# A change to a kernel

A Trainium2 kernel in raw Bass for eight cores. Each change is traced through the code before it is run; then its result is given, and at the end why.

## The inputs

From the reference program:

~~~python
D_MODEL = 1024
BATCH = 1
SEQ = 16384
DEPTH = 1
DEC_BATCH = 8
DEC_SEQ = 32
PAST_LEN = 4096
CHUNK = 64
MIX_WIDTH = D_MODEL
CONV_WIDTH = MIX_WIDTH // 2
CONV_HEADS = 8
CONV_K = 3
CONV_HIST = CONV_K - 1
POOL_WIDTH = MIX_WIDTH - CONV_WIDTH
POOL_WINDOWS = (2, 4, 8, 16)
POOL_GROUPS = len(POOL_WINDOWS)
POOL_GROUP = POOL_WIDTH // POOL_GROUPS
POOL_HIST = max(POOL_WINDOWS) - 1
IN_COLS = 3 * CONV_WIDTH + POOL_WIDTH
D_FF = 4 * D_MODEL
PLE_DIM = 256
EPS = 1e-6
kernel_name = "hybrid_conv_pool_streaming_encoder_step"
def setup_inputs(seed: int = 0) -> dict:
    key = jax.random.key(seed)
    ks = jax.random.split(key, 24)
    f32 = jnp.float32
    nrm = lambda k, s, sc: jax.random.normal(k, s, f32) * sc
    gain = lambda k, s: 1.0 + 0.05 * jax.random.normal(k, s, f32)
    return {
        "x_prompt": nrm(ks[0], (BATCH, SEQ, D_MODEL), 1.0),
        "x_sample": nrm(ks[1], (DEC_BATCH, DEC_SEQ, D_MODEL), 1.0),
        "state_conv": nrm(ks[2], (DEPTH, DEC_BATCH, CONV_HIST, CONV_WIDTH), 1.0),
        "state_pool": nrm(ks[3], (DEPTH, DEC_BATCH, POOL_HIST, POOL_WIDTH), 1.0),
        "p_prompt": nrm(ks[4], (DEPTH, BATCH, SEQ, PLE_DIM), 1.0),
        "p_sample": nrm(ks[5], (DEPTH, DEC_BATCH, DEC_SEQ, PLE_DIM), 1.0),
        "g_mix": gain(ks[6], (DEPTH, D_MODEL)),
        "w_in": nrm(ks[7], (DEPTH, D_MODEL, IN_COLS), D_MODEL ** -0.5),
        "w_conv": nrm(ks[8], (DEPTH, CONV_K, CONV_WIDTH), CONV_K ** -0.5),
        "w_pool": nrm(ks[9], (DEPTH, POOL_GROUPS, POOL_GROUP, POOL_GROUP), POOL_GROUP ** -0.5),
        "pool_scale": gain(ks[10], (DEPTH, POOL_WIDTH)),
        "w_out": nrm(ks[11], (DEPTH, MIX_WIDTH, D_MODEL), MIX_WIDTH ** -0.5),
        "g_mlp": gain(ks[12], (DEPTH, D_MODEL)),
        "w_up": nrm(ks[13], (DEPTH, D_MODEL, D_FF), D_MODEL ** -0.5),
        "w_down": nrm(ks[14], (DEPTH, D_FF, D_MODEL), D_FF ** -0.5),
        "g_ple": gain(ks[15], (DEPTH, D_MODEL)),
        "w_ple": nrm(ks[16], (DEPTH, PLE_DIM, D_MODEL), PLE_DIM ** -0.5),
        "w_ple_gate": nrm(ks[17], (DEPTH, D_MODEL, D_MODEL), D_MODEL ** -0.5),
        "g_final": gain(ks[18], (D_MODEL,)),
    }
~~~

## The kernel

This version passes the check below. Parts that the changes do not touch are left out, as marked.

~~~python
import contextlib
import numpy as np
import concourse.bass as bass
import concourse.mybir as mybir
from concourse.bass_utils import run_bass_kernel_spmd
F32 = mybir.dt.float32
BF16 = mybir.dt.bfloat16
AF = mybir.ActivationFunctionType
ALU = mybir.AluOpType
NCORES = 8
D = 1024
KD = 8
NPT = 2048
NSAMP = 32
NTOK = NPT + NSAMP
NHALO = 16
NT = 5
TS = (416, 416, 416, 416, 416)
OFF = tuple(sum(TS[:t]) for t in range(NT + 1))
assert OFF[NT] == NTOK
TW0 = TS[0] + NHALO
TM = max(TS)
L = NT - 1
LASTP = TS[L] - NSAMP
DFF = 4096
NB = 8
FB = DFF // NB
NI4 = D // 256
EPS = 1e-6
WINDOWS = (2, 4, 8, 16)
ARENA_BYTES = 212736
ZORDER = [("u", 0), ("u", 1), ("u", 2), ("u", 3), ("v", 0), ("v", 1), ("c", 0), ("c", 1), ("b", 0), ("b", 1),
          ("v", 2), ("v", 3), ("c", 2), ("c", 3), ("b", 2), ("b", 3)]
ZBASE = {"b": 0, "c": 512, "v": 1024, "u": 1536}
CHUNK_COLS = tuple(ZBASE[kind] + 128 * c for kind, c in ZORDER[::2])
NCST = 16 + 64 + 68 + 32
TREE_ON_POOL = (
# ... lines 38 to 43 left out
TREE_S_ON_POOL = {(0, 0), (2, 0), (2, 1), (2, 2), (3, 0), (3, 1), (3, 2), (3, 3)}
MS = (352, 352, 344, 344, 344, 344)
NM = len(MS)
MO = tuple(sum(MS[:m]) for m in range(NM + 1))
MM = max(MS)
PAIRS = NM // 2
assert MO[NM] == NTOK
NORMS = ((0, 0), (1, 0), (2, 0), (3, 0), (4, 0), (0, 1), (1, 1), (2, 1), (3, 1), (4, 1), (5, 1),
         (0, 2), (1, 2), (0, 3), (1, 3), (2, 2), (3, 2), (2, 3), (4, 2), (5, 2), (3, 3), (4, 3))
NI = {tg: m for m, tg in enumerate(NORMS)}
SECOND = {(5, 2), (4, 3)}
BEFORE = {m: max(i for i in range(m) if (NORMS[i] in SECOND) == (tg in SECOND)) if tg not in ((0, 0), (5, 2)) else 0 for tg, m in NI.items()}
GATES_IN = ((), (0, 1), (2,))
GATES_AT = 14
LM = NM - 1
UPS = [(p, c, h) for p in range(PAIRS) for ss in ([(0, 1), *((q,) for q in range(2, 8))] if p == 0 else [(q,) for q in range(8)])
       for h in range(2) for q in ss for c in range(4 * q, 4 * q + 4)]
UI = {u: i for i, u in enumerate(UPS)}
UPP = len(UPS) // PAIRS
M1, M2, M6, M5, M7, M3, M4 = range(7)
DORD = [(i, j) for i in range(D // 256) for j in range(7)]
DORD.remove((1, M1))
DORD.insert(2, (1, M1))
DI = {ij: n for n, ij in enumerate(DORD)}
XDONE = 28 * PAIRS
class Seen:
    def __init__(self, h):
        self.h, self.top = h, {}
    def wait_ge(self, sem, n):
        if self.top.get(sem, 0) < n:
            self.top[sem] = n
            self.h.wait_ge(sem, n)
class Bump:
    def __init__(self, base, limit):
        self.p = base
        self.limit = limit
    def take(self, nbytes):
        nbytes = (nbytes + 31) // 32 * 32
        o = self.p
        self.p += nbytes
        assert self.p <= self.limit, ("SBUF arena overflow", self.p, self.limit)
        return o
class Ctx:
    pass
def build_program():
    nc = bass.Bass("TRN2", target_bir_lowering=False)
    stack = contextlib.ExitStack()
    def din(name, shape):
        return nc.dram_tensor(name, list(shape), F32, kind="ExternalInput").ap()
    def dout(name, shape):
        return nc.dram_tensor(name, list(shape), F32, kind="ExternalOutput").ap()
    def sem(name):
        return stack.enter_context(nc.semaphore(name))
# ... lines 97 to 105 left out
    arena = stack.enter_context(nc.sbuf_tensor("arena", [128, ARENA_BYTES // 4], F32))
    PS = [stack.enter_context(nc.psum_tensor("ps%d" % i, [128, 512], F32)) for i in range(8)]
    ACCB = 6
    def vf32(off, n):
        return arena[:, off // 4: off // 4 + n]
    def vbf(off, n):
        return arena[:, off // 4: off // 4 + n // 2].bitcast(BF16)
    per = Bump(0, ARENA_BYTES)
    W = [TW0] + list(TS[1:])
    X = vf32(per.take(KD * (NHALO + NTOK) * 4), KD * (NHALO + NTOK)).rearrange("p (k n) -> p k n", k=KD)
# ... lines 116 to 120 left out
    ones = vf32(per.take(512), 128)
    epsb = vf32(per.take(64), 16)
    RT = [vf32(per.take(TW0 * 4), TW0) for _ in range(4)]
    RM = [vf32(per.take(MM * 4), MM) for _ in range(4)]
# ... lines 125 to 127 left out
    RING = [vbf(win_o + 8192 * q, 4096) for q in range(4)]
    BT = 2 * 16 * MM
    T_o = per.take(6656 + 2 * KD * TW0)
    HA_o = (T_o + 6656, T_o)
    HZ = [vbf(HA_o[i], KD * W[i]).rearrange("p (k n) -> p k n", k=KD) for i in range(2)]
    SQ_o = per.take(KD * TM * 4)
    TMP = [vf32(per.take(MM * 4), MM) for _ in range(6)]
    assert per.p >= T_o + 3 * BT
    U_o = per.p
    def hm(m):
        return vbf(T_o + m % 2 * 2 * KD * MM, KD * MS[m]).rearrange("p (k n) -> p k n", k=KD)
    r = Bump(U_o, ARENA_BYTES)
    mix1_o = r.take(2 * KD * TM)
    CP, CS = Ctx(), Ctx()
    def piece(k, size, dt=4):
        o = r.take(k * size * dt)
        return (vf32(o, k * size) if dt == 4 else vbf(o, k * size)).rearrange("p (k n) -> p k n", k=k)
    CP.n, CS.n = TM, NSAMP
    CP.dT = piece(4, TM, 2)
    wpl = vbf(r.take(1024), 512).rearrange("p (g n) -> p g n", g=4)
    r.p = max(r.p, U_o + BT)
    CP.S, CP.vS, CP.acc, CP.U, CP.hcv = piece(2, TM + 15), piece(2, TM + 2), piece(2, TM), piece(4, TM + 15), piece(4, TM + 2)
    n = NSAMP
    CS.S, CS.vS, CS.U, CS.hcv, CS.acc, CS.dT = piece(2, n + 15), piece(2, n + 2), piece(4, n + 15), piece(4, n + 2), piece(2, n), piece(4, n, 2)
    for i, c in enumerate((CP, CS)):
        c.so = vf32(so_o[i], 68).rearrange("p (c n) -> p c n", c=4)
    mix0_o = r.take(2 * KD * TM)
    MIX = [vbf(o, KD * TM).rearrange("p (k n) -> p k n", k=KD) for o in (mix0_o, mix1_o)]
    wout = vbf(r.take(16384), 8192).rearrange("p (h k n) -> p h k n", h=2, k=KD)
# ... lines 157 to 159 left out
    NS = [vbf(N_o + 4096 * i, 2048).rearrange("p (k n) -> p k n", k=16) for i in range(2)]
    wple = vbf(q.take(4096), 2048).rearrange("p (k n) -> p k n", k=2)
    PT = [vbf(q.take(4 * MM), 2 * MM).rearrange("p (k n) -> p k n", k=2) for _ in range(2)]
    R3 = [vf32(q.take(MM * 4), MM) for _ in range(2)]
    FH = [F_o[key] + 16 * MM for key in ((0, 0), (1, 0), (0, 1), (1, 1))]
    WG = [[vbf(o, 2048).rearrange("p (c k n) -> p c k n", c=2, k=KD) for o in os_] for os_ in (FH, [win_o + 4096 * i for i in range(4)])]
    TMG = [vf32(o + 4096, MM) for o in FH]
    def units(off, p):
        return vbf(off, 16 * MS[2 * p]).rearrange("p (k n) -> p k n", k=16)
    def FB_(p, par, half):
        return units(F_o[par, half], p)
    def TB(p, j):
        return FB_(p, 0, 1) if j == 3 else units(T_o + BT * {2: 0, 1: 1, 4: 2}[j], p)
    g = Bump(U_o, U_o + 4 * BT)
    HG = [vbf(o, KD * MM).rearrange("p (k n) -> p k n", k=KD) for o in (N_o, SQ_o, N_o, T_o, T_o + 2 * KD * MM, N_o)]
    SQA = vf32(SQ_o, KD * TM)
    SQ = SQA[:, 0:7 * TW0].rearrange("p (k n) -> p k n", k=7)
    SQB = vf32(g.take(KD * TM * 4), KD * TM)
    PT.append(vbf(g.take(4 * MM), 2 * MM).rearrange("p (k n) -> p k n", k=2))
    TMG_LAST = [vf32(g.take(MM * 4), MM) for _ in range(6)]
    def xt_(t, full=False):
        return X[:, :, 0 if full and t == 0 else NHALO + OFF[t]:NHALO + OFF[t] + TS[t]]
    def xs(t, k, full=False):
        return xt_(t, full)[:, k, :]
    def xm(m, k):
        return X[:, k, NHALO + MO[m]:NHALO + MO[m] + MS[m]]
    def xm4(m, half):
        return X[:, 4 * half:4 * half + 4, NHALO + MO[m]:NHALO + MO[m] + MS[m]]
    def width(t, g):
        return MS[t] if g else W[t]
    def tmg(m, d):
        b = TMG if m <= GATES_IN[2][-1] else TMG_LAST
        return b[(8 * m + d) % len(b)][:, 0:MS[m]], len(b)
    def scale_at(t, g):
        if g == 0:
            return RT[2 * (t % 2)]
        if g == 1:
            return RM[t % 4]
        if g == 2:
            return RT[t % 4]
        return R3[t % 2]
    def hg(m):
        return HG[m][:, :, 0:MS[m]]
    def sq_at(t, g):
        return SQB if (t, g) in SECOND else SQA
    cst_in, wpl_in, ple_in = sem("cst_in"), sem("wpl_in"), sem("ple_in")
    gate_in = [sem("gate_in%d" % i) for i in range(4)]
# ... lines 207 to 214 left out
    z_mm = {kind: sem("z_mm_" + kind) for kind in "uvcb"}
    pm_mm, o_mm, n_mm, u_mm, d_mm, g_mm = (sem(s + "_mm") for s in ("pm", "o", "n", "u", "d", "g"))
    sq0, sq0v, sq0a = sem("sq0"), sem("sq0v"), sem("sq0a")
    sq, nadd, nsum = sem("sq"), [sem("nadd0"), sem("nadd1")], sem("nsum")
    ln, scale, scale2 = sem("ln"), sem("scale"), sem("scale2")
    xg = [sem("xg%d" % t) for t in range(NT)]
    z_ev = {kind: sem("z_ev_" + kind) for kind in "uvcb"}
    tree, diff, fix, tap0, taps, acc, keep_u, keep_c, pm_ev = (
        sem(s) for s in ("tree", "diff", "fix", "tap0", "taps", "acc", "keep_u", "keep_c", "pm_ev"))
    z_ev_s = {kind: sem("zs_ev_" + kind) for kind in "uvcb"}
    tree_s, diff_s, tap0_s, taps_s, acc_s = (sem(s + "_s") for s in ("tree", "diff", "tap0", "taps", "acc"))
    so_done, so_done_s = sem("so_done"), sem("so_done_s")
    o_ev = sem("o_ev")
    h_done, relu, f_done, d_ev = sem("h_done"), sem("relu"), sem("f_done"), sem("d_ev")
    t_sum = [None] + [sem("t_sum%d" % j) for j in range(1, 5)]
    s_sum = [None] + [sem("s_sum%d" % j) for j in range(1, 5)]
    gh_done, g_sig, g_mul, x_ev = sem("gh_done"), sem("g_sig"), sem("g_mul"), sem("x_ev")
    y_sc, y_done = sem("y_sc"), sem("y_done")
    fsq, fsqp, fsqd, exp_table, fin_ps, fin_sb = (sem(s) for s in ("fsq", "fsqp", "fsqd", "exp_table", "fin_ps", "fin_sb"))
    yv, yp, ya = sem("yv"), sem("yp"), sem("ya")
    ya_4, sb_4, yp_4 = sem("ya_4"), sem("sb_4"), sem("yp_4")
    BANK = {}
    def nth(p, i, j):
        return 28 * p + DI[i, j] + 1
    def tree_at(c, k):
        return c * (c + 1) // 2 + k
    def taken(kind, t, c):
        return [(z_ev[kind], 4 * t + c + 1)] + ([(z_ev_s[kind], c + 1)] if t == L else [])
    def tensor(h):
        pe = Seen(h)
        busy, kept, rot = [[] for _ in range(8)], {ACCB, ACCB + 1}, [0]
        def bank(name, evicted):
            while rot[0] % 8 in kept:
                rot[0] += 1
            b = rot[0] % 8
            rot[0] += 1
            for s, n in busy[b]:
                pe.wait_ge(s, n)
            busy[b] = evicted
            BANK[name] = b
            return PS[b]
        def z(t, i):
            kind, c = ZORDER[i]
            ps = bank(("z", t, kind, c), taken(kind, t, c))
            pe.wait_ge(win_in[i // 2], 16)
            for k in range(KD):
                pe.wait_ge(xg[t], k + 1 if (t, i) == (0, 0) else KD)
                m = h.matmul(ps[:, 0:W[t]], lhsT=win[:, i // 2, k, i % 2 * 128:i % 2 * 128 + 128], rhs=HZ[t % 2][:, k, 0:W[t]],
                             start=(k == 0), stop=(k == 7))
            m.then_inc(z_mm[kind], 1)
        def pm(t, c):
            ps = bank(("pm", t, c), [(pm_ev, 4 * t + c + 1)])
            pe.wait_ge(wpl_in, 16)
            pe.wait_ge(diff, 4 * t + c + 1)
            if t == 0:
                pe.wait_ge(fix, 2 * c + 2)
            n = LASTP if t == L else TS[t]
            m = h.matmul(ps[:, 0:n], lhsT=wpl[:, c, :], rhs=CP.dT[:, c, 0:n], start=True, stop=True)
            if t == L:
                pe.wait_ge(diff_s, c + 1)
                m = h.matmul(ps[:, LASTP:TS[t]], lhsT=wpl[:, c, :], rhs=CS.dT[:, c, :], start=True, stop=True)
            m.then_inc(pm_mm, 1)
        def o(t, d):
            ps = bank(("o", t, d), [(o_ev, 8 * t + d + 1)])
            pe.wait_ge(wout_in[d // 4], 16)
            pe.wait_ge(pm_ev, 4 * t + 4)
            pe.wait_ge(z_ev["b"], 4 * t + 4)
            if t == L:
                pe.wait_ge(z_ev_s["b"], 4)
            for i, k in enumerate((4, 5, 6, 7, 0, 1, 2, 3)):
                m = h.matmul(ps[:, 0:TS[t]], lhsT=wout[:, d // 4, k, (d % 4) * 128:(d % 4) * 128 + 128], rhs=MIX[t % 2][:, k, 0:TS[t]],
                             start=(i == 0), stop=(i == 7))
            m.then_inc(o_mm, 1)
        def total(t, g):
            m, n = NI[t, g], width(t, g)
            ps = bank(("n", t, g), [(y_done, 8 * t + 8)] if g == 3 else [(gh_done, KD * (t + 1))] if g == 2 and t >= 4 else [(ln, m + 1)])
            pe.wait_ge(ones_set, 1)
            pe.wait_ge(nsum, m)
            h.matmul(ps[:, 0:n], lhsT=ones, rhs=scale_at(t, g)[:, 0:n], start=True, stop=True).then_inc(n_mm, 1)
        def up(u):
            p, c, half = UPS[u]
            m, n = 2 * p + half, 16 * p + c // 4
            ps = bank(("u", u), [(relu, u + 1)])
            pe.wait_ge(ring_in[n % 4], 16 * (n // 4 + 1))
            w = RING[n % 4].rearrange("p (k n) -> p k n", k=KD)
            for k in range(KD):
                pe.wait_ge(h_done, KD * m + k + 1)
                mm = h.matmul(ps[:, 0:MS[m]], lhsT=w[:, k, c % 4 * 128:c % 4 * 128 + 128], rhs=hm(m)[:, k, :], start=(k == 0), stop=(k == 7))
            mm.then_inc(u_mm, 1)
        def product(p, i, j):
# ... lines 305 to 313 left out
            if j == M1:
                pe.wait_ge(ring_in[ev % 4], 16 * (ev // 4 + 1))
                w, f = wa[:, :, 0:128], FB_(p, 0, 0)
            elif j == M2:
                pe.wait_ge(ring_in[(ev + 1) % 4], 16 * (ev // 4 + 1))
                w, f = wb[:, :, 0:128], FB_(p, 1, 0)
            elif j == M6:
                pe.wait_ge(s_sum[2], 4 * p + i + 1)
                w, f = NS[1], TB(p, 2)
            elif j == M5:
                pe.wait_ge(s_sum[1], 4 * p + i + 1)
                w, f = wa[:, :, 128:256], TB(p, 1)
            elif j == M7:
                pe.wait_ge(s_sum[3], 4 * p + i + 1)
                w, f = NS[0], TB(p, 3)
            elif j == M3:
                pe.wait_ge(s_sum[4], 4 * p + i + 1)
                pe.wait_ge(f_done, UPP * (p + 1))
# ... lines 332 to 334 left out
            for k in range(16):
                if j in (M1, M2):
                    pe.wait_ge(f_done, UI[p, 2 * k + (j == M2), 0] + 1)
                elif j != M3:
                    pe.wait_ge(t_sum[{M6: 2, M5: 1, M7: 3, M4: 4}[j]], 4 * p + k // 4 + 1)
                mm = h.matmul(ps[:, 0:n], lhsT=w[:, k, :], rhs=f[:, k, :], start=(first and k == 0), stop=(k == 15), skip_group_check=not first)
            mm.then_inc(d_mm, 1)
        def embed(m, d):
            ps = bank(("e", m, d), [(x_ev if m == LM and d >= 6 else g_mul, 8 * m + d + 1)])
            pe.wait_ge(ple_in, 16)
            pe.wait_ge(p_in[m], 16)
            for k in range(2):
                h.matmul(ps[:, 0:MS[m]], lhsT=wple[:, k, d * 128:(d + 1) * 128], rhs=PT[2 if m == LM else m % 2][:, k, 0:MS[m]], start=(k == 0), stop=(k == 1))
        def gate(m, d):
            embed(m, d)
            ps = bank(("g", m, d), [(g_sig, 8 * m + d + 1)])
            at = [p for p in range(PAIRS) if m in GATES_IN[p]]
            pe.wait_ge(gate_in[d // 2], 16 * (at[0] if at else PAIRS))
            w = WG[0 if at else 1][d // 2]
            for k in range(KD):
                pe.wait_ge(gh_done, KD * m + k + 1)
                mm = h.matmul(ps[:, 0:MS[m]], lhsT=w[:, d % 2, k, :], rhs=hg(m)[:, k, :], start=(k == 0), stop=(k == 7))
            mm.then_inc(g_mm, 1)
        def quarter(ps, q):
            a = (0, 2, 4, 6)[q]
            pe.wait_ge(ones_set, 1)
            pe.wait_ge(sq0a, q + 1)
            m = h.matmul(ps[:, 0:TW0], lhsT=ones, rhs=SQ[:, a, :], start=(q == 0), stop=(q == 3))
            if q == 3:
                m.then_inc(n_mm, 1)
        def warm(k, times):
            pe.wait_ge(xg[0], k + 1)
            for _ in range(times):
                h.matmul(PS[ACCB + 1][:, 0:TS[0]], lhsT=HZ[0][:, k, 0:128], rhs=HZ[0][:, k, 0:TS[0]], start=True, stop=True)
        ps = bank(("n", 0, 0), [(ln, 1)])
# ... lines 370 to 434 left out
                product(p, i, j)
        for m in (3, 4, 5):
            for d in range(KD):
                gate(m, d)
                if (m, d) in ((3, 3), (4, 3)):
                    total(m + 1, 2)
                    kept.add(BANK["n", m + 1, 2])
                if m >= 4 and d == 1:
                    kept.discard(BANK["n", m, 2])
                if m == 5 and d == 7:
                    kept.discard(BANK["n", 3, 3])
                if m >= 4 and d == 6:
                    total(m - 1, 3)
                    kept.add(BANK["n", m - 1, 3])
        ps = bank(("n", LM, 3), [])
        for k in range(KD):
            if k in (0, 1, 2, 6):
                pe.wait_ge(fsq, (1, 2, 3, 0, 0, 0, 4)[k])
            elif k == 7:
                pe.wait_ge(fsqd, 1)
            else:
                pe.wait_ge(fsqp, k - 2)
            m = h.matmul(ps[:, 0:MS[LM]], lhsT=ones, rhs=SQA[:, k * TM:k * TM + MS[LM]], start=(k == 0), stop=(k == 7))
        m.then_inc(n_mm, 1)
    def adder(e, h, t, g, half, part):
        m, n, sqs = NI[t, g], width(t, g), sq_at(t, g)
        base = 4 * half * TM
        if part < 2:
            w = (2 * n, n)[part]
            e.wait_ge(sq, 2 * m - 1 + half)
            e.wait_ge(nadd[half], 2 * (m - 1) + part)
            h.tensor_tensor(out=sqs[:, base:base + w], in0=sqs[:, base:base + w], in1=sqs[:, base + w:base + 2 * w], op=ALU.add).then_inc(nadd[half], 1)
            return
        e.wait_ge(nadd[0], 2 * m)
        e.wait_ge(nadd[1], 2 * m)
        if g == 0 and t >= 2:
            e.wait_ge(acc, 4 * (t - 1))
        if g == 1 and t >= 4:
            e.wait_ge(h_done, KD * (t - 3))
        if g == 2:
            e.wait_ge(z_ev["b"], 4 * NT)
            e.wait_ge(z_ev_s["b"], 4)
            e.wait_ge(gh_done, KD * (t - 3) if t >= 4 else 0)
        if g == 3 and t < 2:
            e.wait_ge(o_mm, 8 * NT)
        if g == 3 and t >= 2:
            e.wait_ge(scale, NI[t - 2, 3] + 1)
        h.tensor_tensor(out=scale_at(t, g)[:, 0:n], in0=sqs[:, 0:n], in1=sqs[:, 4 * TM:4 * TM + n], op=ALU.add).then_inc(nsum, 1)
    def tree_add(e, h, t, c, k, sample=False):
        C, done, dif, uev = (CS, tree_s, diff_s, z_ev_s["u"]) if sample else (CP, tree, diff, z_ev["u"])
# ... lines 485 to 499 left out
    def vector(h):
        v = Seen(h)
        def ev(t, kind, c, sample=False):
            C, N = (CS, NSAMP) if sample else (CP, LASTP if t == L else TS[t])
# ... lines 504 to 511 left out
            if kind == "u":
# ... lines 513 to 515 left out
                i = h.tensor_tensor(out=C.U[:, c, 15 - lead:15 + N], in0=src, in1=rt[:, z0 - lead:z0 + N], op=ALU.mult)
            elif kind == "v":
                v.wait_ge(scale2, t + 1)
                v.wait_ge(done["c"], (0 if sample else 4 * t) + c - 1)
                i = h.tensor_tensor(out=C.vS[:, slot, 2 - lead:2 + N], in0=src, in1=r2[:, z0 - lead:z0 + N], op=ALU.mult)
            elif kind == "c":
                v.wait_ge(done["v"], (0 if sample else 4 * t) + c + 1)
                if t and not sample:
# ... lines 524 to 530 left out
        def dif(t, c, sample=False):
            C, n = (CS, NSAMP) if sample else (CP, LASTP if t == L else TS[t])
            v.wait_ge(tree_s if sample else tree, (0 if sample else 10 * t) + tree_at(c, c) + 1)
            if t and not sample:
                v.wait_ge(pm_mm, 4 * (t - 1) + c + 1)
            h.scalar_tensor_tensor(out=C.dT[:, c, 0:n], in0=C.S[:, c % 2, 15:15 + n], scalar=1.0 / WINDOWS[c], in1=C.U[:, c, 15:15 + n],
                                   op0=ALU.mult, op1=ALU.subtract).then_inc(diff_s if sample else diff, 1)
# ... lines 538 to 552 left out
        def add(t, c, k, sample=False):
            if (c, k) not in (TREE_S_ON_POOL if sample else TREE_ON_POOL[t]):
                tree_add(v, h, t, c, k, sample)
        def o_add(t, d):
            v.wait_ge(o_mm, 8 * t + d + 1)
            h.tensor_tensor(out=xs(t, d), in0=xs(t, d), in1=PS[BANK["o", t, d]][:, 0:TS[t]], op=ALU.add).then_inc(o_ev, 1)
        def state_out(C, n, which, done):
            v.wait_ge(z_ev_s["c"] if C is CS else z_ev["c"], 4 if C is CS else 4 * NT)
            h.tensor_copy(out=C.so[:, :, 0:2], in_=C.hcv[:, :, n:n + 2]).then_inc(done, 1)
        def state_out2(C, n, done):
            v.wait_ge(z_ev_s["u"] if C is CS else z_ev["u"], 4 if C is CS else 4 * NT)
            v.wait_ge(done, 1)
            h.tensor_copy(out=C.so[:, :, 2:17], in_=C.U[:, :, n:n + 15]).then_inc(done, 1)
        def xh(m, k):
            p = m // 2
            v.wait_ge(scale, NI[m, 1] + 1)
            v.wait_ge(o_ev, 8 * (m if p == 0 else 3 if p == 1 else 4) + (8 if p else k + 1))
            if p == 0:
                v.wait_ge(z_mm["b"], 4 * (L + m))
            else:
                v.wait_ge(d_mm, nth(p - 1, NI4 - 1, M6))
            h.scalar_tensor_tensor(out=hm(m)[:, k, :], in0=xm(m, k), scalar=gcol[:, 1, k:k + 1], in1=RM[m % 4][:, 0:MS[m]],
                                   op0=ALU.mult, op1=ALU.mult).then_inc(h_done, 1)
        def up_relu(u):
            n = MS[2 * UPS[u][0]]
            v.wait_ge(u_mm, u + 1)
            v.wait_ge(f_done, u - 5)
            h.tensor_scalar_max(out=TMP[u % 6][:, 0:n], in0=PS[BANK["u", u]][:, 0:n], scalar1=0.0).then_inc(relu, 1)
        def hidden_sum(p, j, q):
# ... lines 582 to 589 left out
            else:
                v.wait_ge(t_sum[2], 4 * p + q + 1)
                v.wait_ge(nsum, NI[((5, 1), (1, 3), (2, 3))[p]])
                a, b = FB_(p, 1, 1) if j == 1 else FB_(p, 1, 0), TB(p, 2)
            h.tensor_tensor(out=TB(p, j)[:, ks, :], in0=a[:, ks, :], in1=b[:, ks, :], op=ALU.add if j == 2 else ALU.subtract).then_inc(t_sum[j], 1)
# ... lines 595 to 621 left out
        def d_add(p, i, j):
            n = MS[2 * p]
            v.wait_ge(d_mm, nth(p, i, j))
            v.wait_ge(o_ev, 8 * NT)
            if j in (M2, M7, M3):
                v.wait_ge(d_ev, nth(p, i, {M2: M1, M7: M5, M3: M6}[j]))
            x = xm(2 * p + (j in (M6, M5, M7, M3)), 2 * i + (j in (M5, M7, M4)))
            ps = PS[BANK[{M2: "a", M5: "c", M3: "c"}.get(j, "b"), p, i]][:, 0:n]
            h.tensor_tensor(out=x, in0=x, in1=ps, op=ALU.add).then_inc(d_ev, 1)
        def gh(m, k):
            v.wait_ge(scale, NI[m, 2] + 1)
            v.wait_ge(d_ev, 28 * (m // 2 + 1))
            v.wait_ge(d_mm, nth(m // 2, NI4 - 1, M7) if m < 3 else nth(PAIRS - 1, NI4 - 1, M6 if m < 5 else M7))
            h.scalar_tensor_tensor(out=hg(m)[:, k, :], in0=xm(m, k), scalar=gcol[:, 2, k:k + 1], in1=(PS[BANK["n", m, 2]] if m >= 4 else scale_at(m, 2))[:, 0:MS[m]],
                                   op0=ALU.mult, op1=ALU.mult).then_inc(gh_done, 1)
        def g_prod(m, d):
            v.wait_ge(g_sig, 8 * m + d + 1)
            ps, sig = PS[BANK["e", m, d]][:, 0:MS[m]], tmg(m, d)[0]
            h.tensor_tensor(out=ps if m == LM and d >= 6 else sig, in0=ps, in1=sig, op=ALU.mult).then_inc(g_mul, 1)
        def y(m, k):
            v.wait_ge(scale, NI[m, 3] + 1)
            h.scalar_tensor_tensor(out=xm(m, k), in0=xm(m, k), scalar=gcol[:, 3, k:k + 1], in1=PS[BANK["n", m, 3]][:, 0:MS[m]],
                                   op0=ALU.mult, op1=ALU.mult).then_inc(y_done, 1)
        h.memset(epsb, EPS).then_inc(eps_set, 1)
        h.memset(ones, 1.0 / D).then_inc(ones_set, 1)
        v.wait_ge(cst_in, 16)
        h.tensor_copy(out=CS.U[:, :, 0:15], in_=sthist[:, :, 2:17]).then_inc(hist_set, 1)
# ... lines 649 to 877 left out
        for p in range(PAIRS):
            for u in range(8 if p == 0 else 0, UPP):
                up_relu(UPP * p + u)
                if GATES_IN[p]:
                    m, two = 2 * p - 2, len(GATES_IN[p]) == 2
                    if 9 <= u < 13 or (two and 17 <= u < 21):
                        for k in range(2):
                            gh(m + (u >= 17), 2 * (u - (17 if u >= 17 else 9)) + k)
                    if u in (2, 6):
                        adder(v, h, m + (u == 6), 2, 0, 0)
                        adder(v, h, m + (u == 6), 2, 0, 1)
                    if u in (3, 7):
                        adder(v, h, m + (u == 7), 2, 1, 0)
                        adder(v, h, m + (u == 7), 2, 1, 1)
                        adder(v, h, m + (u == 7), 2, 0, 2)
                    g = u - GATES_AT - 1
                    if 0 <= g < 8 * len(GATES_IN[p]):
                        g_prod(m + g // 8, g % 8)
                    if u == 34 or (two and u == 39):
                        adder(v, h, m + (u == 39), 3, 0, 0)
                        adder(v, h, m + (u == 39), 3, 0, 1)
                    if u == 35 or (two and u == 40):
                        adder(v, h, m + (u == 40), 3, 1, 0)
                        adder(v, h, m + (u == 40), 3, 1, 1)
                        adder(v, h, m + (u == 40), 3, 0, 2)
                    if 40 < u < 45 or (two and 45 <= u < 49):
                        for k in range(2):
# ... lines 905 to 917 left out
            for i, j in DORD:
# ... lines 919 to 941 left out
                if i == NI4 - 1 and j in (M6, M5, M7, M3, M4):
                    for q in {M6: range(3), M5: range(3, 7), M7: range(7, 10), M3: range(10, 13), M4: range(13, 16)}[j]:
                        if last_pair:
                            if q < 8:
                                gh(3, q)
                        else:
                            xh(2 * p + 2 + q // 8, q % 8)
        for half, part in ((0, 0), (0, 1), (1, 0), (1, 1), (0, 2)):
            adder(v, h, 4, 2, half, part)
        for d in range(KD):
            g_prod(3, d)
            if d >= 3 and d < 7:
                gh(4, 2 * d - 6)
                gh(4, 2 * d - 5)
            if d == 6:
                adder(v, h, 5, 2, 0, 0)
                adder(v, h, 5, 2, 0, 1)
        adder(v, h, 5, 2, 1, 0)
        adder(v, h, 5, 2, 1, 1)
        adder(v, h, 5, 2, 0, 2)
        for d in range(KD):
            g_prod(4, d)
            if d >= 5:
                for k in {5: (0, 1), 6: (2, 3, 4), 7: (5, 6, 7)}[d]:
                    gh(5, k)
        for d in range(KD):
            y(3, d)
            g_prod(5, d)
        n = MS[LM]
        for d in (6, 7):
            v.wait_ge(g_mul, 8 * LM + d + 1)
            v.wait_ge(x_ev, 8 * LM + d)
            h.tensor_tensor(out=xm(LM, d), in0=xm(LM, d), in1=PS[BANK["e", LM, d]][:, 0:n], op=ALU.add).then_inc(x_ev, 1)
        v.wait_ge(x_ev, 8 * NM)
        v.wait_ge(nsum, NI[3, 3])
        v.wait_ge(n_mm, NI[3, 3] + 1)
        h.tensor_tensor(out=SQA[:, 7 * TM:7 * TM + n], in0=xm(LM, 7), in1=xm(LM, 7), op=ALU.mult).then_inc(fsqd, 1)
        for k in range(5):
            y(LM - 1, k)
        for k in (0, 2, 4, 6, 7):
            v.wait_ge(fin_ps, 1)
            v.wait_ge(fsq, 4)
            v.wait_ge(fsqp, 3)
            h.scalar_tensor_tensor(out=xm(LM, k), in0=xm(LM, k), scalar=gcol[:, 3, k:k + 1], in1=PS[BANK["n", LM, 3]][:, 0:n],
                                   op0=ALU.mult, op1=ALU.mult).then_inc(yv, 1)
# ... lines 987 to 1003 left out
    def scalar(h):
        a = Seen(h)
        def times_g(t, k):
            if t:
                a.wait_ge(x_in[t][k // 4], 16)
            else:
                a.wait_ge(x0_in[k // 2], 16)
            if t >= 2:
                a.wait_ge(z_mm["b"], 4 * (t - 1))
            a.wait_ge(cst_in, 16)
            h.activation(out=HZ[t % 2][:, k, 0:W[t]], in_=xs(t, k, True), func=AF.Copy, scale=gcol[:, 0, k:k + 1]).then_inc(xg[t], 1)
        def squares(t, g, half):
            m, n = NI[t, g], width(t, g)
            if g == 0:
                a.wait_ge(x_in[t][half], 16)
            elif g == 1:
                a.wait_ge(o_ev, 8 * (0, 1, 2, 3, 4, 4)[t] + 4 * half + 4)
            elif g == 2:
                a.wait_ge(d_ev, 28 * (t // 2 + 1))
                a.wait_ge(d_mm, 28 * (t // 2 + 1))
            else:
                a.wait_ge(x_ev, 8 * t + 4 * half + 4)
                a.wait_ge(g_mm, 8 * (GATES_IN[t // 2 + 1][-1] + 1) if t < 3 else 0)
            a.wait_ge(nsum, BEFORE[m])
            if m == 1:
                a.wait_ge(n_mm, 1)
            out = sq_at(t, g)[:, 4 * half * TM:4 * half * TM + 4 * n].rearrange("p (k n) -> p k n", k=4)
            h.activation(out=out, in_=xm4(t, half) if g else xt_(t, True)[:, 4 * half:4 * half + 4, :], func=AF.Square).then_inc(sq, 1)
        def root(t, g):
            m, n = NI[t, g], width(t, g)
            dst, ps = scale_at(t, g)[:, 0:n], PS[BANK["n", t, g]][:, 0:n]
            a.wait_ge(eps_set, 1)
            a.wait_ge(n_mm, m + 1)
            h.activation(out=dst, in_=ps, func=AF.Ln, bias=epsb[:, 0:1]).then_inc(ln, 1)
            a.wait_ge(ln, m + 1)
            h.activation(out=ps if g == 3 or (g == 2 and t >= 4) else dst, in_=dst, func=AF.Exp, scale=-0.5).then_inc(scale, 1)
            if g == 0:
                a.wait_ge(scale, m + 1)
                if t >= 2:
                    a.wait_ge(z_ev["v"], 4 * (t - 1))
                h.activation(out=RT[2 * (t % 2) + 1][:, 0:n], in_=dst, func=AF.Square).then_inc(scale2, 1)
        def roll_u(t, c):
            a.wait_ge(diff, 4 * t + c + 1)
            if t == 0:
                a.wait_ge(fix, 2 * c + 2)
            h.copy(out=CP.U[:, c, 0:15], in_=CP.U[:, c, TS[t]:TS[t] + 15]).then_inc(keep_u, 1)
        def roll_c(t, c):
            a.wait_ge(taps, 2 * (4 * t + c) + 2)
            h.copy(out=CP.hcv[:, c, 0:2], in_=CP.hcv[:, c, TS[t]:TS[t] + 2]).then_inc(keep_c, 1)
# ... lines 1053 to 1066 left out
        def pool_mix(t, c):
            a.wait_ge(pm_mm, 4 * t + c + 1)
            a.wait_ge(o_mm, 8 * (t - 1))
            h.activation(out=MIX[t % 2][:, 4 + c, 0:TS[t]], in_=PS[BANK["pm", t, c]][:, 0:TS[t]], func=AF.Copy,
                         scale=ccol[:, 12 + c:13 + c]).then_inc(pm_ev, 1)
        def hidden(u):
# ... lines 1073 to 1080 left out
            if GATES_IN[p] and c >= 16:
                a.wait_ge(g_mm, 8 * (GATES_IN[p][-1] + 1))
                a.wait_ge(x_ev, 8 * (GATES_IN[p][-1] + 1))
            h.activation(out=FB_(p, c % 2, half)[:, c // 2, :], in_=TMP[u % 6][:, 0:n], func=AF.Square).then_inc(f_done, 1)
        def sigmoid(m, d):
            out, n = tmg(m, d)
            a.wait_ge(g_mm, 8 * m + d + 1)
            a.wait_ge(x_ev, 8 * m + d + 1 - n)
            h.activation(out=out, in_=PS[BANK["g", m, d]][:, 0:MS[m]], func=AF.Sigmoid).then_inc(g_sig, 1)
        a.wait_ge(eps_set, 1)
# ... lines 1091 to 1216 left out
                        sigmoid(m + g // 8, g % 8)
                    if v in (39, 44)[:len(GATES_IN[p])]:
                        root(m + (v == 44), 3)
                    if v in (31, 36)[:len(GATES_IN[p])]:
                        for half in range(2):
                            squares(m + (v == 36), 3, half)
        for half in range(2):
            squares(4, 2, half)
        for m in (3, 4):
            for d in range(KD):
                sigmoid(m, d)
                if m == 3 and d in (4, 5):
                    squares(5, 2, d - 4)
                if (m, d) in ((3, 3), (4, 4)):
                    root(m + 1, 2)
                if m == 4 and d == 1:
                    squares(3, 3, 1)
                if (m, d) == (3, 7) or (m, d) == (4, 6):
                    squares(m, 3, 0)
                if m == 4 and d == 7:
                    root(3, 3)
        n = MS[LM]
        def final_square(k):
            a.wait_ge(x_ev, 8 * LM + k + 1)
            a.wait_ge(nsum, NI[3, 3])
            h.activation(out=SQA[:, k * TM:k * TM + n], in_=xm(LM, k), func=AF.Square).then_inc(fsq, 1)
        def final_g(k):
            a.wait_ge(x_ev, 8 * LM + k + 1)
            if k == 1:
                a.wait_ge(fsq, 2)
            else:
                a.wait_ge(fsqp, k - 2)
            h.activation(out=xm(LM, k), in_=xm(LM, k), func=AF.Copy, scale=gcol[:, 3, k:k + 1]).then_inc(ya, 1)
        def gain_4(k):
            a.wait_ge(sq, 2 * NI[4, 3])
            h.activation(out=xm(4, k), in_=xm(4, k), func=AF.Copy, scale=gcol[:, 3, k:k + 1]).then_inc(ya_4, 1)
        for d in range(KD):
            sigmoid(LM, d)
            if d == 1:
                squares(LM - 1, 3, 1)
            if d in (2, 3, 6):
                gain_4({2: 5, 3: 6, 6: 7}[d])
            if d == 4:
                final_square(0)
            if d == 5:
                final_square(1)
                final_g(1)
            if d == 6:
                final_square(2)
        root(LM - 1, 3)
        a.wait_ge(scale, NI[4, 3] + 1)
        h.activation(out=R3[0][:, 0:MS[4]], in_=R3[0][:, 0:MS[4]], func=AF.Exp, scale=-0.5).then_inc(sb_4, 1)
        final_square(6)
        final_g(3)
        final_g(5)
        rt, ps = R3[LM % 2], PS[BANK["n", LM, 3]][:, 0:n]
        a.wait_ge(n_mm, len(NORMS) + 1)
        a.wait_ge(scale, NI[3, 3] + 1)
        h.activation(out=rt[:, 0:n], in_=ps, func=AF.Ln, bias=epsb[:, 0:1]).then_inc(ln, 1)
        a.wait_ge(ln, len(NORMS) + 1)
        h.activation(out=ps, in_=rt[:, 0:n], func=AF.Exp, scale=-0.5).then_inc(fin_ps, 1)
        a.wait_ge(fin_ps, 1)
        h.activation(out=rt[:, 0:n], in_=rt[:, 0:n], func=AF.Exp, scale=-0.5).then_inc(fin_sb, 1)
        for k in (6, 7):
            a.wait_ge(yp_4, k - 4)
            h.dma_start(out=yt[4][:, k * MS[4]:(k + 1) * MS[4]], in_=xm(4, k)).then_inc(stored, 16)
        for k in (1, 3, 5):
            a.wait_ge(yp, (k + 1) // 2)
            h.dma_start(out=yt[LM][:, k * n:(k + 1) * n], in_=xm(LM, k)).then_inc(stored, 16)
    def gpsimd(h):
        p = Seen(h)
        loaded = [0]
        def load_win(i):
            h.dma_start(out=win[:, i, :, :], in_=w_in[i].rearrange("p (k n) -> p k n", k=KD)).then_inc(win_in[i], 16)
# ... lines 1291 to 1309 left out
        def load_p(m):
            if m < 2:
                p.wait_ge(o_mm, 8 * NT)
            elif m < LM:
                p.wait_ge(g_mm, 8 * (m - 1))
            else:
                p.wait_ge(d_mm, XDONE)
            h.dma_start(out=PT[2 if m == LM else m % 2][:, :, 0:MS[m]], in_=ppt[m].rearrange("p (k n) -> p k n", k=2)).then_inc(p_in[m], 16)
        def load_gate(p_, i):
            p.wait_ge(d_mm, nth(p_ - 1, NI4 - 1, (M1, M2, M7, M3)[i]))
            h.dma_start(out=WG[0][i], in_=w_gate[i].rearrange("p (c k n) -> p c k n", c=2, k=KD)).then_inc(gate_in[i], 16)
        def add(t, c, k, sample=False):
            if (c, k) in (TREE_S_ON_POOL if sample else TREE_ON_POOL[t]):
                tree_add(p, h, t, c, k, sample)
        def repair(c, j):
            tmp = CP.S[:, 1 - c % 2, 15:31]
            if j == 0:
                p.wait_ge(cst_in, 16)
                p.wait_ge(tree, tree_at(c, c) + 1)
                h.tensor_tensor(out=tmp, in0=CP.S[:, c % 2, 15:31], in1=invc[:, c, :], op=ALU.mult).then_inc(fix, 1)
            else:
                p.wait_ge(fix, 2 * c + 1)
                p.wait_ge(diff, c + 1)
                h.tensor_tensor(out=CP.dT[:, c, 0:16], in0=tmp, in1=CP.U[:, c, 15:31], op=ALU.subtract).then_inc(fix, 1)
        def g_add(m, d):
            p.wait_ge(g_mul, 8 * m + d + 1)
            h.tensor_tensor(out=xm(m, d), in0=xm(m, d), in1=tmg(m, d)[0], op=ALU.add).then_inc(x_ev, 1)
        def norm_adds(t, g, *parts):
            for half, part in parts:
                adder(p, h, t, g, half, part)
        for i in range(8):
            if i == 0:
# ... lines 1342 to 1356 left out
        add(0, 2, 0)
        norm_adds(1, 0, (0, 0))
        repair(2, 0)
        norm_adds(1, 0, (0, 1))
        repair(2, 1)
        add(0, 3, 1)
        norm_adds(1, 0, (1, 0))
        repair(3, 0)
        norm_adds(1, 0, (1, 1))
        repair(3, 1)
        norm_adds(1, 0, (0, 2))
        for c in range(4):
            for k in range(c + 1):
                add(1, c, k)
        norm_adds(2, 0, (0, 0), (0, 1), (1, 0), (1, 1), (0, 2))
        norm_adds(3, 0, (0, 0), (1, 0), (0, 1), (1, 1), (0, 2))
        add(2, 1, 1)
        add(2, 2, 0)
        add(2, 2, 2)
        norm_adds(4, 0, (0, 0), (1, 0))
        add(2, 3, 2)
        norm_adds(4, 0, (0, 1))
        add(2, 3, 3)
        norm_adds(4, 0, (1, 1), (0, 2))
        add(3, 0, 0)
        add(3, 1, 1)
        add(3, 2, 0)
        add(3, 2, 2)
        norm_adds(0, 1, (0, 1), (1, 0), (1, 1))
        add(3, 3, 1)
        norm_adds(0, 1, (0, 2))
        add(3, 3, 3)
        norm_adds(1, 1, (0, 0), (1, 0), (1, 1), (0, 2))
        norm_adds(2, 1, (0, 0), (0, 1), (1, 0), (1, 1), (0, 2))
        add(4, 0, 0, True)
        add(4, 1, 0)
# ... lines 1393 to 1404 left out
        ALLP = ((0, 0), (1, 0), (0, 1), (1, 1), (0, 2))
        norm_adds(3, 1, *ALLP)
        p.wait_ge(o_mm, 8 * NT)
        h.dma_start(out=wple, in_=w_ple.rearrange("p (k n) -> p k n", k=2)).then_inc(ple_in, 16)
        load_p(0)
        load_p(1)
        load()
        norm_adds(4, 1, *ALLP)
        load(2)
        norm_adds(5, 1, *ALLP)
        load(7)
        for p_ in range(1, PAIRS):
# ... lines 1417 to 1435 left out
        for i in range(4):
            h.dma_start(out=WG[1][i], in_=w_gate[i].rearrange("p (c k n) -> p c k n", c=2, k=KD)).then_inc(gate_in[i], 16)
        load_p(4)
        load_p(5)
        for m in (3, 4, 5):
            if m == 3:
                for d in range(7):
                    g_add(3, d)
                norm_adds(3, 3, (0, 0))
                g_add(3, 7)
                norm_adds(3, 3, (0, 1))
            else:
                g_add(m, 0)
                norm_adds(m - 1, 3, (1, 0))
                g_add(m, 1)
                norm_adds(m - 1, 3, (1, 1), (0, 2))
                g_add(m, 2)
                g_add(m, 3)
            if m == 4:
                g_add(m, 4)
                norm_adds(m, 3, (0, 0))
                g_add(m, 5)
                norm_adds(m, 3, (0, 1))
                g_add(m, 6)
                g_add(m, 7)
        n = MS[LM]
        def square(k, done):
            h.tensor_tensor(out=SQA[:, k * TM:k * TM + n], in0=xm(LM, k), in1=xm(LM, k), op=ALU.mult).then_inc(done, 1)
        p.wait_ge(nsum, NI[3, 3])
        p.wait_ge(x_ev, 8 * LM + 4)
        square(3, fsqp)
        g_add(LM, 4)
        g_add(LM, 5)
        p.wait_ge(x_ev, 8 * LM + 5)
        square(4, fsqp)
        p.wait_ge(x_ev, 8 * LM + 6)
        square(5, fsqp)
        for i, k in enumerate((5, 6, 7)):
            p.wait_ge(ya_4, i + 1)
            p.wait_ge(sb_4, 1)
            h.tensor_tensor(out=xm(4, k), in0=xm(4, k), in1=R3[0][:, 0:MS[4]], op=ALU.mult).then_inc(yp_4, 1)
        for i, k in enumerate((1, 3, 5)):
            p.wait_ge(ya, i + 1)
            p.wait_ge(fin_sb, 1)
            h.tensor_tensor(out=xm(LM, k), in0=xm(LM, k), in1=R3[LM % 2][:, 0:n], op=ALU.mult).then_inc(yp, 1)
    def sync(h):
        s = Seen(h)
        h.dma_start(out=cst, in_=cstd).then_inc(cst_in, 16)
        for q in range(4):
            h.dma_start(out=X[:, 2 * q:2 * q + 2, 0:TW0], in_=xt[0][:, 2 * q * TW0:(2 * q + 2) * TW0].rearrange("p (k n) -> p k n", k=2)).then_inc(x0_in[q], 16)
        for t in range(2, NT):
            if t == 2:
# ... lines 1488 to 1498 left out
        def store(m, k):
            s.wait_ge(y_done, 8 * m + k + 2)
            h.dma_start(out=yt[m][:, k * MS[m]:(k + 2) * MS[m]].rearrange("p (k n) -> p k n", k=2),
                        in_=X[:, k:k + 2, NHALO + MO[m]:NHALO + MO[m] + MS[m]]).then_inc(stored, 16)
# ... lines 1503 to 1522 left out
def _cst(core, w_conv, pool_scale, sconv, spool, gains):
    out = np.empty((128, NCST), np.float32)
    out[:, 0:12] = w_conv.reshape(12, 128).T
    out[:, 12:16] = pool_scale.reshape(4, 128).T
    for g, w in enumerate(WINDOWS):
        cnt = np.minimum(np.arange(16) + 1, w) if core == 0 else np.full(16, w)
        out[:, 16 + 16 * g:32 + 16 * g] = (1.0 / cnt.astype(np.float32))[None, :]
    hist = np.concatenate([sconv, spool], axis=0).reshape(17, 4, 128)
    out[:, 80:148] = hist.transpose(2, 1, 0).reshape(128, 68)
    out[:, 148:180] = np.stack(gains).reshape(32, 128).T
    return out
def _rows(w, k):
    return np.ascontiguousarray(w.reshape(k, 128, -1).transpose(1, 0, 2).reshape(128, -1))
# ... lines 1536 to 1570 left out
    def state(a):
        return np.ascontiguousarray(a.reshape(128, 4, 17).transpose(2, 1, 0).reshape(17, 512))
# ... lines 1573 to 1577 left out
~~~

## The check

Each version is built for the chip and then run in the instruction-level simulator with its race detector on. The run must end, and the outputs must be finite and agree with the reference within bounds. A version can fail by a data race, a semaphore race, a deadlock, NaN or inf, wrong values, a read of memory that it has not written, or a refusal by the build. The simulator fills memory that was never written with NaN and refuses most reads of bytes that still belong to an earlier tile.

## Change 1, to the kernel above

~~~diff
--- before.py
+++ after.py
@@ -230,7 +230,7 @@
     s_sum = [None] + [sem("s_sum%d" % j) for j in range(1, 5)]
     gh_done, g_sig, g_mul, x_ev = sem("gh_done"), sem("g_sig"), sem("g_mul"), sem("x_ev")
     y_sc, y_done = sem("y_sc"), sem("y_done")
-    fsq, fsqp, fsqd, exp_table, fin_ps, fin_sb = (sem(s) for s in ("fsq", "fsqp", "fsqd", "exp_table", "fin_ps", "fin_sb"))
+    fsq, fsqp, fsqd, sq01, fin_ps, fin_sb = (sem(s) for s in ("fsq", "fsqp", "fsqd", "sq01", "fin_ps", "fin_sb"))
     yv, yp, ya = sem("yv"), sem("yp"), sem("ya")
     ya_4, sb_4, yp_4 = sem("ya_4"), sem("sb_4"), sem("yp_4")
     BANK = {}
@@ -447,14 +447,16 @@
                     total(m - 1, 3)
                     kept.add(BANK["n", m - 1, 3])
         ps = bank(("n", LM, 3), [])
-        for k in range(KD):
-            if k in (0, 1, 2, 6):
-                pe.wait_ge(fsq, (1, 2, 3, 0, 0, 0, 4)[k])
-            elif k == 7:
+        for k in range(1, KD):
+            if k == 1:
+                pe.wait_ge(sq01, 1)
+            elif k < 4:
+                pe.wait_ge(fsq, k + 1)
+            elif k < 7:
+                pe.wait_ge(fsqp, k - 3)
+            else:
                 pe.wait_ge(fsqd, 1)
-            else:
-                pe.wait_ge(fsqp, k - 2)
-            m = h.matmul(ps[:, 0:MS[LM]], lhsT=ones, rhs=SQA[:, k * TM:k * TM + MS[LM]], start=(k == 0), stop=(k == 7))
+            m = h.matmul(ps[:, 0:MS[LM]], lhsT=ones, rhs=SQA[:, k * TM:k * TM + MS[LM]], start=(k == 1), stop=(k == 7))
         m.then_inc(n_mm, 1)
     def adder(e, h, t, g, half, part):
         m, n, sqs = NI[t, g], width(t, g), sq_at(t, g)
@@ -956,18 +958,19 @@
             if d == 6:
                 adder(v, h, 5, 2, 0, 0)
                 adder(v, h, 5, 2, 0, 1)
-        adder(v, h, 5, 2, 1, 0)
-        adder(v, h, 5, 2, 1, 1)
-        adder(v, h, 5, 2, 0, 2)
         for d in range(KD):
+            if d < 3:
+                adder(v, h, 5, 2, *((1, 0), (1, 1), (0, 2))[d])
             g_prod(4, d)
-            if d >= 5:
-                for k in {5: (0, 1), 6: (2, 3, 4), 7: (5, 6, 7)}[d]:
-                    gh(5, k)
+            for k in {4: (0, 1, 2, 3), 5: (4, 5), 6: (6, 7)}.get(d, ()):
+                gh(5, k)
+        n = MS[LM]
         for d in range(KD):
             y(3, d)
             g_prod(5, d)
-        n = MS[LM]
+            if d == 6:
+                v.wait_ge(fsq, 2)
+                h.tensor_tensor(out=SQA[:, TM:TM + n], in0=SQA[:, TM:TM + n], in1=SQA[:, 0:n], op=ALU.add).then_inc(sq01, 1)
         for d in (6, 7):
             v.wait_ge(g_mul, 8 * LM + d + 1)
             v.wait_ge(x_ev, 8 * LM + d)
@@ -1229,7 +1232,7 @@
                     squares(5, 2, d - 4)
                 if (m, d) in ((3, 3), (4, 4)):
                     root(m + 1, 2)
-                if m == 4 and d == 1:
+                if m == 4 and d == 3:
                     squares(3, 3, 1)
                 if (m, d) == (3, 7) or (m, d) == (4, 6):
                     squares(m, 3, 0)
@@ -1242,10 +1245,8 @@
             h.activation(out=SQA[:, k * TM:k * TM + n], in_=xm(LM, k), func=AF.Square).then_inc(fsq, 1)
         def final_g(k):
             a.wait_ge(x_ev, 8 * LM + k + 1)
-            if k == 1:
-                a.wait_ge(fsq, 2)
-            else:
-                a.wait_ge(fsqp, k - 2)
+            a.wait_ge(fsq, k + 1 if k < 4 else 0)
+            a.wait_ge(fsqp, k - 3 if k >= 4 else 0)
             h.activation(out=xm(LM, k), in_=xm(LM, k), func=AF.Copy, scale=gcol[:, 3, k:k + 1]).then_inc(ya, 1)
         def gain_4(k):
             a.wait_ge(sq, 2 * NI[4, 3])
@@ -1254,8 +1255,8 @@
             sigmoid(LM, d)
             if d == 1:
                 squares(LM - 1, 3, 1)
-            if d in (2, 3, 6):
-                gain_4({2: 5, 3: 6, 6: 7}[d])
+            if d in (2, 3, 4):
+                gain_4(d + 3)
             if d == 4:
                 final_square(0)
             if d == 5:
@@ -1263,10 +1264,10 @@
                 final_g(1)
             if d == 6:
                 final_square(2)
+                final_square(3)
         root(LM - 1, 3)
         a.wait_ge(scale, NI[4, 3] + 1)
         h.activation(out=R3[0][:, 0:MS[4]], in_=R3[0][:, 0:MS[4]], func=AF.Exp, scale=-0.5).then_inc(sb_4, 1)
-        final_square(6)
         final_g(3)
         final_g(5)
         rt, ps = R3[LM % 2], PS[BANK["n", LM, 3]][:, 0:n]
@@ -1448,7 +1449,9 @@
                 g_add(m, 0)
                 norm_adds(m - 1, 3, (1, 0))
                 g_add(m, 1)
-                norm_adds(m - 1, 3, (1, 1), (0, 2))
+                norm_adds(m - 1, 3, (1, 1))
+                p.wait_ge(n_mm, NI[5, 2] + 1)
+                norm_adds(m - 1, 3, (0, 2))
                 g_add(m, 2)
                 g_add(m, 3)
             if m == 4:
@@ -1461,15 +1464,12 @@
         n = MS[LM]
         def square(k, done):
             h.tensor_tensor(out=SQA[:, k * TM:k * TM + n], in0=xm(LM, k), in1=xm(LM, k), op=ALU.mult).then_inc(done, 1)
-        p.wait_ge(nsum, NI[3, 3])
-        p.wait_ge(x_ev, 8 * LM + 4)
-        square(3, fsqp)
         g_add(LM, 4)
         g_add(LM, 5)
-        p.wait_ge(x_ev, 8 * LM + 5)
-        square(4, fsqp)
-        p.wait_ge(x_ev, 8 * LM + 6)
-        square(5, fsqp)
+        p.wait_ge(nsum, NI[3, 3])
+        for k in (4, 5, 6):
+            p.wait_ge(x_ev, 8 * LM + k + 1)
+            square(k, fsqp)
         for i, k in enumerate((5, 6, 7)):
             p.wait_ge(ya_4, i + 1)
             p.wait_ge(sb_4, 1)
~~~

### Trace

**Step 1. The hunks.**
- Semaphores: the name `exp_table` goes and `sq01` comes.
- `tensor`, final sum: seven matmuls, k = 1..7, with new waits on `sq01`, `fsq`, `fsqp`, `fsqd`.
- `vector`: the (5,2) adders with half 1 and part 2 spread over `g_prod(4,0..2)`; `gh(5,k)` moves to d = 4, 5, 6; a new add SQA[1] += SQA[0] after `g_prod(5,6)`; `n` is assigned earlier.
- `scalar`: `squares(3,3,1)` moves from d = 1 to d = 3; `final_g` waits change; `gain_4(7)` moves to d = 4; `final_square(3)` comes and `final_square(6)` goes.
- `gpsimd`: a wait on `n_mm` before adder (m-1,3) part 2; squares 4, 5, 6 replace 3, 4, 5, after `g_add(LM,5)`.

**Step 2. Numbers.** Counting NORMS gives NI[4,2]=18, NI[5,2]=19, NI[3,3]=20, NI[4,3]=21. Norm 0 uses `quarter`, so `nsum` reads m after norm m and `n_mm` reads m+1. The new Pool wait is therefore `n_mm` >= 20, the matmul of `total(5,2)`. Its producer waits `pe.wait_ge(nsum, m)` with m = 19.

**Step 3. Can `nsum` be raised by Vector and Pool out of order?** Pool's (3,3) part 2 waits for `nadd` 40 in both halves. That covers Vector's (5,2) pair adds, but not its part 2, which now sits just before `g_prod(4,2)`. The two increments would be unordered on `nadd` alone. `p.wait_ge(n_mm, NI[5,2] + 1)` closes this: `n_mm` 20 follows PE's wait for `nsum` 19. For m = 5 `Seen` drops the wait, and (4,3) comes later on Pool.

**Step 4. Does the new Pool wait close a cycle?** At m = 4 Pool stands after `g_add(4,1)`, so `x_ev` is 34.
- `total(5,2)` follows `gate(4,3)` on PE and needs Vector's part 2.
- Vector gets there after `g_prod(4,1)`, which needs `sigmoid(4,1)`, whose wait is `x_ev` >= 32+1+1-6 = 28.
- `sigmoid(4,3)` needs 30. `squares(3,3,1)` needs 32, which is `g_add(3,7)`.
- The bank waits before `total(5,2)` are on earlier `g_sig` and `g_mul`, with lag at most the gates already issued.

Nothing here needs `g_add(4,2)`. The first sigmoid that does is `sigmoid(5,0)`, at `x_ev` 35. No cycle.

**Step 5. Pool adds for (3,3), half 1.** Part 0 waits `sq` >= 40 and `nadd[1]` >= 38. `sq` 40 is `squares(3,3,1)`, now after `sigmoid(4,3)`; `sq` 39 was given after `sigmoid(3,7)` and 41 comes after `sigmoid(4,6)`, so the order on ACT holds. `nadd[1]` 38 comes from Vector's (1,1) at d = 1, between `g_prod(4,0)` and `g_prod(4,1)`. Pool reaches part 0 after `g_add(4,0)`, which needs `g_mul` 33 from `g_prod(4,0)`. Vector's (1,0) and (1,1) wait `sq` >= 38 and `nadd[1]` 36 and 37, all given earlier. Each count has one source at a time.

**Step 6. Is SQB overwritten while the later adders still read it?** `squares(4,3,0)` waits `nsum` >= BEFORE[21]. Among SECOND norms below 21 that is 19, the completion of (5,2) part 2. The later position is covered. `squares(4,3,0)` also needs `x_ev` 36, `g_add(4,3)`, which follows Pool's wait closed in step 4.

**Step 7. `gh(5,k)` earlier.** At d = 4 Vector waits for `scale` 20. `root(5,2)` is on ACT right after `sigmoid(4,4)`, and needs `n_mm` 20. `g_prod(4,4)` needs only `sigmoid(4,4)`. ACT does not need Vector beyond d = 2 for that root, so there is no cycle. The order k = 0..7 is 4+2+2, so `gh_done` keeps its meaning KD*5+k+1. The destination N_o stays guarded by the `d_mm` wait through M7 of the last `i`, the last reader of NS[0]; M6 reads NS[1] and precedes M7 in DORD. The earlier readers of `hg(2)` at N_o are `gate(2)`: `GATES_IN[2]` places them inside pair 2, but the PE lines that issue them are left out. The guard itself is unaltered.

**Step 8. The new Vector add.** It waits `fsq` >= 2. ACT's order is `final_square(0)` at d = 4, (1) at d = 5, (2) and (3) at d = 6, so 2 means squares 0 and 1 have landed. Those squares wait `nsum` >= 20, so the last read of SQA by (3,3) is done. The operands are SBUF, fp32, all on the same partitions, out over in0 exactly; two SBUF inputs start in quadrant 0, so the Trainium skill's quadrant hazard on VectorE does not arise. PE's first matmul, k = 1 with `start=True`, waits `sq01` 1. Thus term 0 is counted once, within term 1.

**Step 9. Remaining seven terms.** k = 2 waits `fsq` 3 and k = 3 waits 4: squares 2 and 3 on ACT. k = 4, 5, 6 wait `fsqp` 1, 2, 3: Pool's squares in that order. k = 7 waits `fsqd`. `stop` falls at 7. All eight columns enter, and `n_mm` still becomes 23 = len(NORMS)+1, which the final Ln awaits. The bank calls and their order are unaltered.

**Step 10. Does the tail block?** Pool at m = 5: part (1,0) of (4,3) needs `sq` 42, from ACT after `sigmoid(5,1)`, with `x_ev` 40. Then g_adds 2..5 bring `x_ev` to 46. ACT's `final_square(3)` at d = 6 needs 44, and sits before `sigmoid(5,7)`; 44 needs only `g_prod(5,3)`. Vector's wait on `fsq` 2 follows `g_prod(5,6)`, and ACT gave it before `sigmoid(5,6)`. Pool's square 6 needs `x_ev` 47 from Vector, which needs `g_prod(5,7)` and 46. `total(4,3)`, ahead of `gate(5,7)`, needs `nsum` 21, from Pool before `g_add(5,2)`. All advance.

**Step 11. In-place writes of xm(LM,k) after their squares.** `final_g(1)` waits `fsq` 2. `final_g(3)` waits `fsq` 4, which is square 3. `final_g(5)` waits `fsqp` 2, square 5. A wait for 0 is dropped by `Seen`. Vector's tail writes 0, 2, 4, 6, 7 after `fsq` 4 and `fsqp` 3; square 6, now Pool's, is the third `fsqp`. Square 7 is Vector's own, and `fin_ps` follows the PE sum that waited on `fsqd`. Square 6 reads after `x_ev` 47, the Vector write of that row.

**Step 12. `gain_4` and names.** `gain_4(5)`, (6), (7) at d = 2, 3, 4 wait `sq` 42, given at d = 1, and `ya_4` keeps order 5, 6, 7. Vector's `y(LM-1, k)` covers only 0..4. `exp_table` has no use in the printed lines; whether the omitted lines of `scalar` use it cannot be seen. `n = MS[LM]` precedes its first new use.

**Step 13. Weighing.** No printed line yields a fault. The riskiest access is Pool's `nsum` increment for (3,3) against Vector's delayed one for (5,2), closed by `p.wait_ge(n_mm, NI[5, 2] + 1)`. Next is the in-place SQA sum, closed by `v.wait_ge(fsq, 2)` and `pe.wait_ge(sq01, 1)`. The forecast is that the version passes.

Verdict before the run: it passes the check (chance of passing: 91 in 100).

### Result

The version passed the check. It also gave the right result on a Trainium2 chip.

## Why change 1 passed

A near version failed with a semaphore race:

~~~text
SemaphoreRace: Pool (I-5895) increments semaphore 159:nsum from 19 to 20 and is not ordered after PE (I-5161)'s wait for it >= 19, which can be met by DVE (I-8856) (incremented it to 19) and also by this update: on hardware the wait may pass after either.
~~~

From that version to this one:

~~~diff
--- before.py
+++ after.py
@@ -1450,5 +1450,7 @@
                 norm_adds(m - 1, 3, (1, 0))
                 g_add(m, 1)
-                norm_adds(m - 1, 3, (1, 1), (0, 2))
+                norm_adds(m - 1, 3, (1, 1))
+                p.wait_ge(n_mm, NI[5, 2] + 1)
+                norm_adds(m - 1, 3, (0, 2))
                 g_add(m, 2)
                 g_add(m, 3)
~~~

The weakest place is `nsum`, a count that Vector and Pool both raise. Vector's part 2 of norm (5,2) takes it from 18 to 19, and Pool's part 2 of (3,3) takes it from 19 to 20. PE's `total(5, 2)` waits for 19.

In the kernel before the change, Vector's part 2 stood ahead of `g_prod(4, 0)`. Pool's `g_add(4, 0)` waits on that `g_mul`, so Pool's increment came later. The change moves part 2 to just before `g_prod(4, 2)`, while Pool has waited only for `g_mul` of (4,0) and (4,1). The `nadd` waits cover Vector's pair adds, not its part 2.

The near version lacks only `p.wait_ge(n_mm, NI[5, 2] + 1)`. The message names the pair: Pool I-5895 raises `nsum` unordered after PE I-5161's wait for 19, which DVE I-8856 or Pool could meet. PE could then total (5,2) before its sum is written; that failure on a chip is not run.

With the line, Pool waits for `n_mm` 20, which the `total(5, 2)` matmul gives after PE's wait has passed. The message faults an increment that could meet the wait and is ordered neither after it nor after the increments that the wait counted; with the line, Pool's increment is ordered after the wait. No cycle follows, since that matmul needs `x_ev` no higher than 32, and Pool stands there at 34.

The trace in hindsight. The forecast was right. Step 3 decided it: it found the two `nsum` increments unordered on `nadd` alone and named the closing line; the message confirms that pair.

Step 4's claim about bank waits, "lag at most the gates already issued", was asserted without walking the rotation. Step 7 left the earlier reads of N_o by `gate(2)` to unprinted PE lines, and its "last reader of NS[0]" also rests on the left-out weights of M3 and M4. Step 12 could not see whether `exp_table` was still used. The pass shows that none of these is a fault in the build or the simulator, though not which product reads NS[0] last; the chip run gave the right result.

To carry over. When an adder that raises a shared counter is moved later on one engine, check that the next increment by another engine still comes after it, or after the wait for that count; waits on the operands' semaphores may not order the two increments.
